# A change to a kernel

A Trainium2 kernel in Tile. Each change is traced through the code before it is run; then its result is given, and at the end why.

## The inputs

From the reference program:

~~~python
D_MODEL = 2048
BATCH = 1
SEQ = 256
DEPTH = 2
MIX_WIDTH = 2048
CONV_WIDTH = 1024
CONV_KERNEL = 31
MOBA_HEADS = 8
MOBA_HEAD_DIM = 128
MOBA_WIDTH = MOBA_HEADS * MOBA_HEAD_DIM
MOBA_BLOCK = 256
MOBA_TOPK = 3
MOBA_QCHUNK = 32
EVEN_IN = 3 * CONV_WIDTH + 4 * MOBA_WIDTH
DSA_HEADS = 16
DSA_HEAD_DIM = 128
DSA_WIDTH = DSA_HEADS * DSA_HEAD_DIM
Q_LORA = 512
KV_LORA = 256
IDX_HEADS = 16
IDX_DIM = 64
DSA_TOPK_MAX = 256
DSA_QCHUNK = 128
ODD_IN = Q_LORA + KV_LORA + IDX_DIM + IDX_HEADS + DSA_WIDTH
N_EVEN = (DEPTH + 1) // 2
N_ODD = DEPTH // 2
EPS = 1e-6
DEPTH_2 = 1
CHUNK = 64
GDN_HEAD_DIM = 128
GDN_WIDTH = D_MODEL // 2
GDN_HEADS = GDN_WIDTH // GDN_HEAD_DIM
SC_WIDTH = D_MODEL - GDN_WIDTH
GDN_CONV = 4
SC_CONV = 3
FFN_CONV = 3
N_MEM = 256
XATTN_HEADS = 4
XATTN_HEAD_DIM = D_MODEL // XATTN_HEADS
D_FF = ((8 * D_MODEL // 3 + 255) // 256) * 256
N_MIX_IN = 4 * GDN_WIDTH + 2 * GDN_HEADS + 3 * SC_WIDTH
_drawn_inputs = setup_inputs
def setup_inputs(seed=0):
    out = dict(first_inputs(seed))
    for name, value in second_inputs(seed + 1).items():
        if name != "x":
            out[name + "_2"] = value
    return out
def setup_inputs(seed=0):
    import zlib
    import numpy as np
    out = dict(_drawn_inputs(seed))
    spreads = {}
    factors = {'even_norm': 7.387,
     'even_b_glu': 8.0,
     'even_b_dw': 5.939,
     'even_conv_ln_g': 8.0,
     'even_conv_ln_b': 8.0,
     'even_b_pw': 6.928,
     'odd_norm': 4.069,
     'odd_q_norm': 5.566,
     'odd_kv_norm': 8.0,
     'odd_ik_ln_g': 5.506,
     'odd_ik_ln_b': 6.53,
     'mix_norm_2': 3.703,
     'gdn_out_norm_2': 34.821,
     'xattn_norm_2': 8.0,
     'mem_norm_2': 8.0,
     'ffn_norm_2': 21.149,
     'final_norm_2': 7.853}
    for name, (base, spread) in spreads.items():
        noise = np.random.default_rng([zlib.crc32(name.encode()), seed]).standard_normal(out[name].shape)
        drawn = base * np.exp(spread * noise) if base else spread * noise
        out[name] = jnp.asarray(drawn.astype(out[name].dtype))
    for name, factor in factors.items():
        out[name] = (out[name] * factor).astype(out[name].dtype)
    return out
~~~

## The kernel

This version passes the check below. Parts that the changes do not touch are left out, as marked.

~~~python
from collections import deque
from contextlib import ExitStack
import numpy as np
import concourse.bass as bass
from concourse import mybir
F32 = mybir.dt.float32
F32R = mybir.dt.float32r
AF = mybir.ActivationFunctionType
OP = mybir.AluOpType
AX = mybir.AxisListType
P = 128
T = 256
# ... lines 13 to 23 left out
VOFF = {}
# ... lines 25 to 29 left out
def masks():
    i = np.arange(P)
    same = lambda b: (i[:, None] // b) == (i[None, :] // b)
    row, col = i[:, None], i[None, :]
    causal = np.where(col <= row, 0.0, NEG)
    causal384 = np.concatenate([causal, np.zeros((P, P)), causal], 1)
    utri = (row <= col).astype(np.float64)
    mincl = np.where(row <= col, 0.0, NEG)
    up = []
    for b in (16, 32, 64):
        up.append((same(2 * b) & ((row // b) % 2 == 0) & ((col // b) % 2 == 1)).astype(np.float64))
    c0 = np.concatenate([np.eye(P), causal384], 1).astype(np.float32)
    c1 = np.concatenate([utri, np.ones((P, P)), mincl, same(16).astype(np.float64)] + up, 1).astype(np.float32)
    return c0, c1
def units(w):
    k, m = w.shape
    return w.reshape(k // P, P, m // P, P).transpose(2, 0, 1, 3).reshape(-1, P, P)
def pack(u, n=UNITS):
    return np.ascontiguousarray(u.reshape(-1, n, P, P).transpose(0, 2, 1, 3).reshape(-1, P, n * P))
def pack_wide(w, nk=2):
    k, m = w.shape
    return np.ascontiguousarray(
        w.reshape(k // (P * nk), nk, P, m // 512, 512).transpose(3, 0, 2, 1, 4).reshape(-1, P, nk * 512))
def cols(v):
    return v.reshape(-1, P).T
def feature_major(a):
    return np.ascontiguousarray(a.T.reshape(-1, P, a.shape[0]).transpose(1, 0, 2))
def layout(i):
    even_in = i["even_w_in"][0]
    odd_in = i["odd_w_in"][0]
    odd_in = np.concatenate([odd_in[:, :848], np.zeros((2048, 48), np.float32), odd_in[:, 848:]], 1)
    mix_in = i["w_mix_in_2"][0]
    mix_in = np.concatenate(
        [mix_in[:, :4096], mix_in[:, 4112:], mix_in[:, 4096:4112], np.zeros((2048, 112), np.float32)], 1)
    def late_first(w):
        return np.concatenate([w[1024:], w[:1024]], 0)
    def last_last(w):
        return np.concatenate([w[1024:1920], w[:1024], w[1920:]], 0)
    qb = units(i["odd_w_qb"][0]).reshape(8, 2, 4, P, P)
    uk = np.stack([units(i["odd_w_uk"][0, h].T) for h in range(16)]).reshape(8, 2, 2, P, P)
    uv = i["odd_w_uv"][0].reshape(8, 2, 2, P, P).transpose(0, 2, 1, 3, 4).reshape(8, 4, P, P)
    heads = np.concatenate([uv, np.concatenate([qb, uk], 2).reshape(8, 12, P, P)], 1)
    taps = lambda w: w.T.reshape(-1, P, w.shape[0]).transpose(1, 0, 2).reshape(P, -1)
    v = {
# ... lines 74 to 77 left out
        "ik_g": np.concatenate([i["odd_ik_ln_g"][0]] * 2)[:, None],
        "ik_b": np.concatenate([i["odd_ik_ln_b"][0]] * 2)[:, None],
# ... lines 80 to 82 left out
        "a_log": np.broadcast_to(i["gdn_a_log_2"][0], (P, 8)),
        "dt_bias": np.broadcast_to(i["gdn_dt_bias_2"][0], (P, 8)),
# ... lines 85 to 87 left out
    c0, c1 = masks()
    return {
        "x": feature_major(i["x"][0]), "mem": feature_major(i["mem_2"][0]),
        "vec": np.ascontiguousarray(np.concatenate([v[n] for n, _ in VEC], 1)),
        "c0": c0, "c1": c1,
        "even_in": pack(units(np.concatenate([even_in[:, :5120], even_in[:, 6144:]], 1))),
        "even_v": pack_wide(even_in[:, 5120:6144]), "even_pw": pack(units(i["even_w_pw"][0])),
        "even_out": pack(units(late_first(i["even_w_out"][0]))),
        "odd_in": pack(units(odd_in)), "odd_iq": pack(units(i["odd_w_iq"][0])),
        "odd_heads": pack(heads.reshape(-1, P, P)), "odd_out": pack(units(i["odd_w_out"][0])),
        "mix_in": pack(units(mix_in)), "mix_out": pack(units(last_last(i["w_mix_out_2"][0]))),
        "xq": pack(units(i["w_xq_2"][0])), "xk": pack(units(i["w_xk_2"][0])), "xv": pack_wide(i["w_xv_2"][0]),
        "xo": pack(units(i["w_xo_2"][0])), "up": pack(units(i["w_ffn_up_2"][0])),
        "down": np.concatenate([pack_wide(w) for w in np.split(i["w_ffn_down_2"][0], 2)]),
        "gain2": np.ascontiguousarray(np.broadcast_to(i["final_norm_2"], (P, 2048))),
    }
class XT:
    def __init__(self, ap=None):
        self.ap, self.done = ap, set()
    def parts(self, i):
        return self.ap[:, i, :T], self.ap[:, i, T:]
class Program:
    AHEAD = 3
    RAW = 5
    CONV = 1.45
    def __init__(self, nc, tc, ctx, d, out):
        self.nc, self.tc, self.ctx, self.d, self.out = nc, tc, ctx, d, out
        pool = lambda name, bufs=1, **k: ctx.enter_context(tc.tile_pool(name=name, bufs=bufs, **k))
        self.const = pool("const")
        self.ring = pool("ring")
        self.big = pool("big")
        self.tmp = pool("tmp")
        self.psum = pool("psum", space=bass.MemoryType.PSUM)
        self.tasks, self.bg, self.credit, self.rate = [], deque(), 0.0, 0
        self.evs, self.r_ok, self.one = [], True, False
# ... lines 123 to 126 left out
    def name(self, s):
        self.n += 1
        return f"{s}_{self.n}"
    def t(self, pool, tag, shape, bufs=1, dt=F32):
        return pool.tile(list(shape), dt, tag=tag, name=self.name(tag), bufs=bufs)
    def ps(self, tag="sd", bufs=4):
        return self.psum.tile([P, 512], F32, tag=tag, name=self.name(tag), bufs=bufs)
    def v(self, name, i=0, n=1):
        o, _ = VOFF[name]
# ... lines 136 to 143 left out
    def split_hi(self):
        hi = self.t(self.ring, "hi", (P, 1024), bufs=self.AHEAD + 2, dt=F32R)
        self.nc.scalar.activation(hi, self.raws[len(self.high)], AF.Copy)
        self.high.append(hi)
    def split(self):
# ... lines 149 to 151 left out
        lo = self.t(self.ring, "lo", (P, 1024), bufs=self.AHEAD + 1, dt=F32R)
        self.nc.vector.tensor_sub(lo, self.raws.pop(n), self.high[n].bitcast(F32))
        self.half.append((self.high[n], lo))
        self.load()
    def unit(self, width=1):
        n, o = divmod(self.uo, 8)
        last = len(self.plan)
        while len(self.half) < min(n + 1 + self.AHEAD, last):
            self.split()
        if o >= 4 and len(self.high) < min(n + 2 + self.AHEAD, last):
            self.split_hi()
        self.uo += width
        hi, lo = self.half[n]
        if n:
            self.half[n - 1] = self.high[n - 1] = None
        s = slice(o * P, (o + width) * P)
        return hi[:, s], lo[:, s]
    def sub(self):
        for e in list(self.evs):
            if (self.r_ok or not e[1]) and next(e[0], True):
                self.evs.remove(e)
        self.credit = self.credit + self.rate if self.bg else 0.0
        while self.bg and self.credit >= 1:
            self.credit -= 1
            g = self.bg.popleft()
            if next(g, True) is None:
                self.bg.insert(min(1, len(self.bg)), g)
        for g in list(self.tasks):
            if next(g, True):
                self.tasks.remove(g)
    @staticmethod
    def pause(n):
        for _ in range(n):
            yield
    def until(self, ready):
        while not ready():
            self.sub()
    def mtile(self, xt, nk, ev, r=False, every=4):
        mm = self.nc.tensor.matmul
        one = self.one
        ps = self.ps("mm", 3)
        if one:
            ps = ps[:, :T]
        def high(i, hi):
            if one:
                mm(ps, hi, xt.parts(i)[0], start=i == 0, stop=False)
                mm(ps, hi, xt.parts(i)[1], start=False, stop=False)
            else:
                mm(ps, hi, xt.ap[:, i, :], start=i == 0, stop=False)
        def low(i, lo):
            mm(ps[:, :T], lo, xt.parts(i)[0], start=False, stop=i == nk - 1)
        for i in range(0, nk, 2):
            pair = range(i, min(i + 2, nk))
            w = []
            for j in pair:
                self.until(lambda: j in xt.done)
                w.append(self.unit())
                high(j, w[-1][0])
            for j, (_, lo) in zip(pair, w):
                low(j, lo)
            if (i + 2) % every == 0 and i + 2 < nk:
                self.sub()
        self.evs.append((ev(ps), r))
        self.sub()
    def wide(self, xt, nk, width, ev, ts=(0, 1), bank=("mm", 3)):
        mm = self.nc.tensor.matmul
        n = width * P
        def step(ps, t, k, hi, lo):
            a, b = (xt.ap[:, k, o + t * P:o + (t + 1) * P] for o in (0, T))
            mm(ps[:, :n], a, hi, start=k == 0, stop=False)
            mm(ps[:, :n], b, hi, start=False, stop=False)
            mm(ps[:, :n], a, lo, start=False, stop=k == nk - 1)
        if nk * width <= 8:
            w = []
            for k in range(nk):
                self.until(lambda: k in xt.done)
                w.append(self.unit(width))
            for t in range(2):
                ps = self.ps("o", 1) if t else self.ps("mm", 3)
                for k in range(nk):
                    step(ps, t, k, *w[k])
                ev(t, ps)
        else:
            ps = {t: self.ps(*bank) for t in ts}
            for k in range(nk):
                self.until(lambda: k in xt.done)
                hi, lo = self.unit(width)
                for t in ts:
                    step(ps[t], t, k, hi, lo)
                if k < nk - 1:
                    self.sub()
            for t in ts:
                ev(t, ps[t])
        self.sub()
    def merge(self, ps, out=None, r=False):
# ... lines 247 to 264 left out
    def hilo(self, xt, k, y):
        h = xt.ap[:, k, :T]
        self.nc.scalar.activation(h, y, AF.Copy)
        yield
        self.nc.vector.tensor_sub(xt.ap[:, k, T:], y, h.bitcast(F32))
# ... lines 270 to 280 stand in the diff
        self.acc = [self.t(self.tmp, f"acc{j}", (P, T), 1) for j in range(n)]
        self.summed = 0
    def fin_x(self, m, ps, xt, gain, scales=(None,)):
        nc = self.nc
        x = self.x[:, m, :]
        nc.vector.tensor_add(x, ps[:, :T], x)
        nc.vector.tensor_add(x, ps[:, T:], x)
        yield
        if xt is not None:
            h = xt.ap[:, m, :T]
            nc.scalar.activation(h, x, AF.Copy, scale=gain)
        sq = []
        for j, s in enumerate(scales):
            sq.append(self.acc[j] if m == 0 else self.t(self.tmp, f"sq{j}", (P, T), 1))
            nc.scalar.activation(sq[j], x, AF.Square, **({} if s is None else {"scale": s}))
        yield
        if xt is not None:
            nc.vector.scalar_tensor_tensor(xt.ap[:, m, T:], x, gain, h.bitcast(F32), op0=OP.mult, op1=OP.subtract)
            xt.done.add(m)
        if m:
            for a, q in zip(self.acc, sq):
                nc.vector.tensor_add(a, a, q)
        self.summed += 1
    def rsqrt_mean(self, out, ps, n):
        self.nc.vector.tensor_scalar(out, ps, 1.0 / n, EPS, op0=OP.mult, op1=OP.add)
        self.power(out, out)
    def make_r(self):
        nc = self.nc
        self.r_ok = False
# ... lines 310 to 319 stand in the diff
            self.bcast_row(ps, c[:, 2 + t:3 + t], t)
        self.r = self.t(self.tmp, "r", (P, T), 2)
        nc.scalar.activation(self.r, ps[:, :T], AF.Copy)
        self.r_ok = True
    def make_r2(self):
        nc = self.nc
        self.r_ok = False
# ... lines 327 to 338 stand in the diff
        self.rsqrt_mean(c[:, 4:6], c[:, 0:2], 2048)
        yield
        nc.vector.tensor_mul(c[:, 4:6], c[:, 4:6], c[:, 2:4])
        yield
        ps = self.ps()
# ... lines 344 to 352 left out
        for m in range(16):
            yield
            x = self.x[:, m, :]
            nc.vector.scalar_tensor_tensor(x, x, self.v("final_norm", m), r1, op0=OP.mult, op1=OP.mult)
    def attn_head(self, pool, qt, kt, vt, mask, scales, done):
        nc = self.nc
        mm = nc.tensor.matmul
        ps = self.ps()
        mm(ps[:, 0:P], qt[:, 0:P], kt[:, 0:P], start=True, stop=True)
        mm(ps[:, P:384], qt[:, P:T], kt, start=True, stop=True)
        s = self.t(pool, "s", (P, 384), 2)
        c = self.t(pool, "sc", (P, 8), 2)
        halves = (slice(0, P), slice(P, 384))
        for t, h in enumerate(halves):
            nc.vector.scalar_tensor_tensor(s[:, h], ps[:, h], scales[t], mask[:, h], op0=OP.mult, op1=OP.add)
        for t, h in enumerate(halves):
            nc.vector.tensor_reduce(c[:, t:t + 1], s[:, h], axis=AX.X, op=OP.max, negate=True)
        yield
        for t, h in enumerate(halves):
# ... lines 372 to 374 left out
        for t, h in enumerate(halves):
            nc.vector.tensor_scalar(s[:, h], s[:, h], c[:, 4 + t:5 + t], None, op0=OP.mult)
        yield from self.pause(3)
        ps = self.ps()
        for j in range(3):
# ... lines 380 to 386 stand in the diff
        yield from done(ps)
    def setup(self):
        nc = self.nc
        self.x = self.big.tile([P, 16, T], F32, tag="x", name="x")
# ... lines 391 to 399 stand in the diff
        x, dx = self.x, self.d["x"]
        part = lambda a, n: (x[:, a:a + n, :], dx[:, a:a + n, :])
        nc.sync.dma_start(self.vec[:, :16], self.d["vec"][:, :16])
# ... lines 403 to 413 left out
        nc.sync.dma_start(c0, self.d["c0"])
    def new_xt(self, pool=None, tag="xt", n=16, bufs=2):
        return XT(self.t(pool or self.big, tag, (P, n, 2 * T), bufs, F32R))
    def square_sum(self, acc, x, scratch):
        nc = self.nc
        sq = scratch.ap[:, 0:8, :].bitcast(F32).rearrange("p m (h t) -> p (m h) t", h=2)
        for j in range(4):
            yield from self.pause(3)
# ... lines 422 to 427 left out
        nc.vector.tensor_add(acc, sq[:, 0, :], sq[:, 1, :])
    def first_xt(self):
        nc = self.nc
        xt = self.new_xt()
        self.start_norm()
        for j in range(4):
            for m in range(4 * j, 4 * j + 4):
                g = self.v("even_norm", m)
                nc.scalar.activation(xt.ap[:, m, :T], self.x[:, m, :], AF.Copy, scale=g)
                nc.vector.scalar_tensor_tensor(xt.ap[:, m, T:], self.x[:, m, :], g, xt.ap[:, m, :T].bitcast(F32),
                                               op0=OP.mult, op1=OP.subtract)
                xt.done.add(m)
# ... lines 440 to 447 left out
    def even(self, xt):
        nc = self.nc
        with self.tc.tile_pool(name="even", bufs=1) as pool:
            u = self.t(pool, "u", (P, 8, T + 30))
            nc.gpsimd.memset(u[:, :, 0:30], 0.0)
            y = [self.t(pool, "y", (P, 4, T), 3) for _ in range(2)]
            sga = self.t(pool, "sga", (P, 8, T))
            val = self.t(pool, "val", (P, 2, 1024))
            yt = self.new_xt()
            w = lambda i, j: self.v("w_dw", i * 31 + j)
            convs = [0]
            def conv(i):
                a = y[i // 4][:, i % 4, :]
                nc.vector.tensor_scalar(a, u[:, i, 0:T], w(i, 0), self.v("b_dw", i), op0=OP.mult, op1=OP.add)
                yield
                for j in range(1, 31):
                    nc.vector.scalar_tensor_tensor(a, u[:, i, j:j + T], w(i, j), a, op0=OP.mult, op1=OP.add)
# ... lines 465 to 472 left out
            def ev_val(i, ps):
# ... lines 474 to 476 left out
                nc.vector.scalar_tensor_tensor(u[:, i, 30:], z, self.v("b_glu", i), sg.pop(i), op0=OP.add, op1=OP.mult)
                self.bg.append(conv(i))
# ... lines 479 to 483 left out
            def ln():
# ... lines 485 to 487 left out
                def total(a, b):
                    yield
                    nc.vector.tensor_add(u[:, 0:4, 0:T], a, b)
                    nc.vector.tensor_add(u[:, 0:2, 0:T], u[:, 0:2, 0:T], u[:, 2:4, 0:T])
# ... lines 492 to 501 stand in the diff
                    self.bcast_row(ps, c[:, t:t + 1], t)
                for j in range(4):
                    a = y[j // 2][:, 2 * (j % 2):2 * (j % 2) + 2, :]
                    nc.vector.tensor_sub(a, a, ps[:, None, :T].to_broadcast([P, 2, T]))
                for j in range(2):
# ... lines 507 to 515 stand in the diff
                for t in range(2):
                    self.bcast_row(ps, c[:, 4 + t:5 + t], t)
                for j in range(4):
# ... lines 519 to 526 left out
                lo = []
                xp.parts = lambda i: (hi[:, i, :], lo[i // 4][:, i % 4, :])
# ... lines 529 to 531 left out
                for j in range(2):
                    lo.append(self.t(pool, "y", (P, 4, T), 3, F32R))
                    nc.vector.tensor_sub(lo[j], y[j], hi[:, 4 * j:4 * j + 4, :].bitcast(F32))
                    xp.done.update(range(4 * j, 4 * j + 4))
# ... lines 536 to 541 left out
            def ev_bg(h, ps):
# ... lines 543 to 546 left out
                self.tasks.append(head(h, g))
            def head(h, g):
                q, k = (hd.pop((h, w)) for w in ("q", "k"))
                def done(ps):
# ... lines 551 to 553 left out
                    yield from self.hilo(yt, h, o)
# ... lines 555 to 564 left out
            for i in range(8):
                self.mtile(xt, 16, lambda ps: ev_gt(i, ps), True)
                self.mtile(xt, 16, lambda ps: ev_val(i, ps), True)
            rs = self.t(pool, "rs", (P, 2))
            nc.vector.tensor_scalar(rs, self.rc[:, 2:4], 128.0 ** -0.5, None, op0=OP.mult)
            rs = [rs[:, 0:1], rs[:, 1:2]]
            rv = [self.rc[:, 2 + t:3 + t] for t in range(2)]
            self.tasks.append(ln())
# ... lines 573 to 575 left out
            for i in range(8):
                self.mtile(xt, 16, lambda ps: ev_gate(i, ps), True)
            for h in range(8):
                if h > 2:
                    self.mtile(xt, 16, lambda ps: ev_q(h, ps))
                self.mtile(xt, 16, lambda ps: ev_k(h, ps), True)
                self.mtile(xt, 16, lambda ps: ev_bg(h, ps), True)
            self.one = True
            for i in range(8):
                self.mtile(xp, 8, lambda ps: ev_pw(i, ps))
            self.one = False
            return self.out_proj(yt, "odd_norm")
    def odd(self, xt, gain):
        nc = self.nc
        mm = nc.tensor.matmul
        with self.tc.tile_pool(name="odd", bufs=1) as pool:
            yt = self.new_xt()
            cq = [self.t(pool, "sg", (P, T), 12) for _ in range(4)]
            ckv = [self.t(pool, "sg", (P, T), 12) for _ in range(2)]
# ... lines 595 to 602 left out
            def norm(src, n, dst, gain, acc):
                for j in range(n):
                    sq = acc if j == 0 else self.t(self.tmp, "sq0", (P, T), 1)
                    nc.scalar.activation(sq, src[j], AF.Square)
# ... lines 607 to 616 stand in the diff
                for t in range(2):
                    self.bcast_row(ps, c[:, 2 + t:3 + t], t)
                for j in range(n):
                    nc.vector.scalar_tensor_tensor(src[j], src[j], self.v(gain, j), ps[:, :T],
                                                   op0=OP.mult, op1=OP.mult)
# ... lines 622 to 624 left out
            def ev_cq(m, ps):
                yield from self.merge(ps, out=cq[m], r=True)
                if m == 3:
                    self.tasks.append(norm(cq, 4, cqx, "q_norm", self.t(pool, "s", (P, T), 2)))
            def ev_ckv(m, ps):
                yield from self.merge(ps, out=ckv[m], r=True)
                if m == 1:
                    self.tasks.append(norm(ckv, 2, ckx, "kv_norm", self.t(pool, "s", (P, T), 2)))
            def ev_ik(ps):
                z = yield from self.merge(ps, out=self.t(pool, "pt", (P, T), 2), r=True)
                self.tasks.append(ik_norm(z))
            def ik_norm(z):
                yield
                ps = self.ps()
                for t in range(2):
                    nc.tensor.transpose(ps[:, t * P:(t + 1) * P], z[:, t * P:(t + 1) * P], self.ident)
# ... lines 641 to 645 left out
                nc.vector.tensor_scalar(iw, a[:, :, 64:80], (16 * 64) ** -0.5, None, op0=OP.mult)
                nc.vector.tensor_reduce(c[:, 0:2], a[:, :, 0:64], axis=AX.X, op=OP.add)
                nc.vector.tensor_scalar(c[:, 0:2], c[:, 0:2], 1.0 / 64, None, op0=OP.mult)
# ... lines 649 to 654 left out
                self.rsqrt_mean(c[:, 4:6], c[:, 2:4], 64)
# ... lines 656 to 675 left out
            def gates(*hs):
                for h in hs:
                    self.mtile(xt, 16, lambda ps: ev_gate(h, ps), True)
# ... lines 679 to 682 left out
            def index(j, iq):
# ... lines 684 to 700 left out
                if j == 7:
                    self.bg.append(topk())
            def topk():
                c = self.t(pool, "top", (P, 16))
                nc.vector.scalar_tensor_tensor(score, self.causal, LOW / NEG, score, op0=OP.mult, op1=OP.add)
                for _ in range(8):
# ... lines 707 to 711 left out
                nc.vector.tensor_scalar(mask, score, 2 * LOW, NEG, op0=OP.is_gt, op1=OP.mult)
                nc.vector.tensor_add(mask, mask, self.causal)
                ok.add("mask")
# ... lines 715 to 717 left out
            def head(h, e, v):
                for _ in range(2 + 2 * e):
                    yield
                q, k = hd.pop((h, "q")), hd.pop((h, "k"))
                def done(ps):
# ... lines 723 to 725 left out
                    nc.vector.scalar_tensor_tensor(o, ps[:, :T], 0.5, sg.pop(h), op0=OP.mult, op1=OP.mult)
                    yield
                    yield from self.hilo(yt, h, o)
                vs = [v[:, t, e * P:(e + 1) * P] for t in range(2)]
                yield from self.attn_head(pool, q, k, vs, mask, (128.0 ** -0.5,) * 2, done)
            for m in range(4):
                self.mtile(xt, 16, lambda ps: ev_cq(m, ps), True)
            for m in range(2):
                self.mtile(xt, 16, lambda ps: ev_ckv(m, ps), True)
            self.mtile(xt, 16, ev_ik, True)
            self.rate = 1
            gates(0, 1, 2)
            for j in range(8):
                self.until(lambda: "ik" in ok and scored[0] >= j - 2)
# ... lines 740 to 746 stand in the diff
                self.wide(ckx, 2, 2, lambda t, ps: nc.scalar.activation(v[:, t, :], ps[:, :T], AF.Copy))
                self.one = True
                for h in (2 * j, 2 * j + 1):
                    self.mtile(cqx, 4, lambda ps: ev_q(h, "q", ps))
                    self.mtile(ckx, 2, lambda ps: ev_q(h, "k", ps))
# ... lines 752 to 760 stand in the diff
        with self.tc.tile_pool(name="mix", bufs=1) as pool:
            c1 = self.t(pool, "c1", (P, 7 * P))
            nc.sync.dma_start(c1, self.d["c1"])
            utri, every, mincl, near = (c1[:, P * j:P * (j + 1)] for j in range(4))
            up = c1[:, 4 * P:].rearrange("p (l c) -> p l c", l=3)
            dram = self.ctx.enter_context(self.tc.tile_pool(name="blocks", bufs=2, space=bass.MemoryType.DRAM))
            yt = self.new_xt()
# ... lines 768 to 774 left out
            def ev_ba(ps):
                z = yield from self.merge(ps, out=self.t(pool, "og", (P, T)), r=True)
                self.tasks.append(gates(z))
            def gates(z):
                yield
                ps = self.ps()
                for t in range(2):
                    nc.tensor.transpose(ps[:, t * P:(t + 1) * P], z[:, t * P:(t + 1) * P], self.ident)
                ab = self.t(pool, "ab", (P, 2, 16))
                e = self.t(pool, "gtmp", (P, 4, 16))
                e0, e1, e2, e3 = (e[:, j, :].rearrange("p (t h) -> p t h", t=2) for j in range(4))
                for t in range(2):
                    nc.vector.tensor_copy(ab[:, t, :], ps[:, t * P:t * P + 16])
                    nc.vector.tensor_add(e1[:, t, :], ab[:, t, 8:16], self.v("dt_bias", 0, 8))
                yield
                nc.scalar.activation(e0, ab[:, :, 0:8], AF.Exp, scale=-1.0)
                nc.scalar.activation(e3[:, 0, :], self.v("a_log", 0, 8), AF.Exp)
                nc.vector.scalar_tensor_tensor(e2, e1, -1.0, e1, op0=OP.mult, op1=OP.max)
                yield
                nc.scalar.activation(e2, e2, AF.Exp, scale=-1.0)
                nc.scalar.activation(e2, e2, AF.Ln, bias=1.0)
                nc.vector.tensor_scalar(e0, e0, 1.0, None, op0=OP.add)
                nc.vector.reciprocal(beta, e0)
                yield
                nc.vector.scalar_tensor_tensor(e1, e1, 0.0, e2, op0=OP.max, op1=OP.add)
                for t in range(2):
                    nc.vector.scalar_tensor_tensor(gcol[:, t, :], e1[:, t, :], -1.0, e3[:, 0, :],
                                                   op0=OP.mult, op1=OP.mult)
                yield from self.pause(3)
                ps = self.ps()
                g = gcol.rearrange("p t h -> p (t h)")
                mm(ps[:, 0:16], utri, g, start=True, stop=True)
                mm(ps[:, 16:32], every, g, start=True, stop=True)
                nc.vector.tensor_copy(gate[:, 1, :], ps[:, 0:16])
                nc.vector.tensor_sub(gate[:, 2, :], ps[:, 16:32], gate[:, 1, :])
                yield
                ok.append(True)
            state, ok = {}, []
            def causal_conv(z, w, n, y):
                nc.scalar.activation(y, z[:, 3:], AF.Copy, scale=w(n - 1))
                yield
                for j in range(n - 2, -1, -1):
                    o = 3 - (n - 1 - j)
                    nc.vector.scalar_tensor_tensor(y, z[:, o:o + T], w(j), y, op0=OP.mult, op1=OP.add)
# ... lines 819 to 822 left out
            def ev_qkv(h, e, ps):
# ... lines 824 to 831 left out
                qk, vf, _ = state[h]
                nc.scalar.activation((qk[:, :T], qk[:, T:], vf)[e], y, AF.Silu)
                if e == 2:
                    self.tasks.append(head(h))
# ... lines 836 to 838 left out
                g = self.t(pool, "sz", (P, T), 4)
                nc.scalar.activation(g, z, AF.Silu)
                state[h][2] = g
# ... lines 842 to 848 stand in the diff
                qk, vf, _ = state[h]
                wide = [slice(T + t * P, T + (t + 1) * P) for t in range(2)]
                c = self.t(pool, "hc", (P, 24), 5)
                pt, pq = self.ps(), self.ps()
                for t in range(2):
                    nc.tensor.transpose(pt[:, halves[t]], qk[:, wide[t]], self.ident)
                    nc.tensor.transpose(pq[:, halves[t]], qk[:, halves[t]], self.ident)
                for t in range(2):
                    nc.tensor.transpose(pt[:, wide[t]], vf[:, halves[t]], self.ident)
# ... lines 858 to 861 left out
                nc.vector.tensor_scalar(c[:, 0:4], c[:, 0:4], EPS, None, op0=OP.add)
# ... lines 863 to 869 left out
                for t in range(2):
                    nc.vector.scalar_tensor_tensor(ends[:, t, :], pg[:, halves[t]], gcum[:, t, h:h + 1], mincl,
                                                   op0=OP.subtract, op1=OP.add)
# ... lines 873 to 876 left out
                nc.vector.tensor_mul(c[:, 8:10], c[:, 8:10], beta[:, :, h])
                nc.vector.tensor_mul(c[:, 10:12], c[:, 2:4], c[:, 6:8])
                nc.vector.tensor_scalar(c[:, 14:16], c[:, 4:6], P ** -0.5, None, op0=OP.mult)
# ... lines 880 to 886 stand in the diff
                    pk = self.ps()
                    n = 2 * T - t * T
                    mm(pk[:, :n], qk[:, wide[t]], both[:, :, t * P:], start=True, stop=True)
                    nc.vector.scalar_tensor_tensor(
# ... lines 891 to 893 left out
                        op0=OP.mult, op1=OP.mult)
# ... lines 895 to 899 left out
                if x == 0:
                    first[h // 2] = self.t(pool, "first", (P, 4, 16), 2)
                nc.vector.tensor_reduce(first[h // 2][:, 2 * x:2 * x + 2, :],
                                        tmp.rearrange("p t (g i) -> p t i g", i=16), axis=AX.X, op=OP.add)
                state[h] += [m, vb, c, kk]
                if x == 1:
                    self.tasks.append(invert(h // 2))
                    for j in (h - 1, h):
                        self.tasks.append(solve(j))
            def invert(n):
# ... lines 910 to 912 left out
                w, xt_ = (self.t(pool, f"blk{j}", (32, T), 1) for j in range(2))
# ... lines 914 to 916 left out
                nc.gpsimd.dma_start(a.rearrange("x p i -> p x i"), first.pop(n))
                nc.gpsimd.dma_start(w, rows(a))
                yield from self.pause(5)
# ... lines 920 to 934 left out
            def solve(h):
# ... lines 936 to 997 left out
                mm(po[:, P:T], m[:, P:T], out[0], start=True, stop=False)
                mm(po[:, P:T], m[:, 512:512 + P], out[1], start=False, stop=True)
                lanes[lane] = True
                held.remove(h)
                for t, s in enumerate(halves):
# ... lines 1003 to 1007 left out
                nc.vector.tensor_scalar(c[:, 16:18], c[:, 16:18], 1.0 / P, EPS, op0=OP.mult, op1=OP.add)
# ... lines 1009 to 1013 left out
                for t, s in enumerate(halves):
                    nc.scalar.activation(og[:, s], po[:, s], AF.Copy, scale=c[:, 20 + t:21 + t])
                yield from self.pause(3)
                ps = self.ps()
                for s in halves:
                    nc.tensor.transpose(ps[:, s], og[:, s], self.ident)
                y = og
                nc.vector.scalar_tensor_tensor(y, ps[:, :T], self.v("out_norm"), state.pop(h)[2],
                                               op0=OP.mult, op1=OP.mult)
                busy["o"] = False
                yield
                yield from self.hilo(yt, 7 + h, y)
            sc = {}
            def ev_sc(i, e, ps):
                if e == 0:
                    sc[i] = yield from self.merge(ps, out=self.t(pool, "scc", (P, T), 1), r=True)
                elif e == 1:
                    z = padded()
                    y = yield from self.merge(ps, r=True)
                    while i not in sc:
                        yield
                    nc.vector.tensor_mul(z[:, 3:], y, sc[i])
                    yield
                    sc[i] = self.t(pool, "scy", (P, T), 1)
# ... lines 1038 to 1047 stand in the diff
                if kind == "h":
                    for e in range(3):
                        self.mtile(xt, 16, lambda ps: ev_qkv(i, e, ps), True)
                elif kind == "z":
                    self.mtile(xt, 16, lambda ps: ev_z(i, ps), True)
                else:
                    for e in range(3):
                        self.mtile(xt, 16, lambda ps: ev_sc(i, e, ps), True)
            return self.out_proj(yt, "xattn_norm")
    @staticmethod
# ... lines 1058 to 1063 left out
    def cross(self, xt):
        nc = self.nc
        mm = nc.tensor.matmul
        scale = 512.0 ** -0.5
        with self.tc.tile_pool(name="cross", bufs=1) as pool:
# ... lines 1069 to 1072 left out
            q = self.t(pool, "q", (P, 16, T))
            ready = []
            def mem_norm():
# ... lines 1076 to 1085 stand in the diff
                for t in range(2):
                    self.bcast_row(ps, c[:, 2 + t:3 + t], t)
                r = self.t(pool, "macc", (P, T), 2)
                nc.vector.tensor_copy(r, ps[:, :T])
                for m in range(16):
                    nc.vector.scalar_tensor_tensor(mem[:, m, :], mem[:, m, :], self.v("mem_norm", m), r,
                                                   op0=OP.mult, op1=OP.mult)
# ... lines 1093 to 1095 left out
            self.tasks.append(mem_norm())
            def ev_q(m, ps):
                yield from self.merge(ps, out=q[:, m, :], r=True)
            for m in range(16):
                self.mtile(xt, 16, lambda ps: ev_q(m, ps), True)
            yt = self.new_xt()
            val, probs = [], {}
            def weigh(h, kt):
                yield from self.pause(2)
                ps = self.ps()
                for t in range(2):
                    for j in range(4):
                        mm(ps[:, t * T:(t + 1) * T], q[:, 4 * h + j, t * P:(t + 1) * P], kt[:, j, :],
# ... lines 1109 to 1111 left out
                nc.vector.tensor_reduce(c[:, 0:2], ps.rearrange("p (t k) -> p t k", t=2), axis=AX.X, op=OP.max)
                nc.vector.tensor_scalar(c[:, 0:2], c[:, 0:2], -scale, None, op0=OP.mult)
# ... lines 1114 to 1118 left out
                for t in range(2):
                    nc.vector.tensor_scalar(p[:, t, :], p[:, t, :], c[:, 4 + t:5 + t], None, op0=OP.mult)
                yield from self.pause(2)
                ps = self.ps()
                for k in range(2):
                    for t in range(2):
                        nc.tensor.transpose(ps[:, k * T + t * P:k * T + (t + 1) * P], p[:, t, k * P:(k + 1) * P], self.ident)
# ... lines 1126 to 1155 left out
    def ffn(self, xt):
        nc = self.nc
        with self.tc.tile_pool(name="ffn", bufs=1) as pool:
# ... lines 1159 to 1186 left out
            def turn():
# ... lines 1188 to 1190 left out
                for g in range(4):
                    for t in range(2):
                        yield from self.pause(3)
                        ps = self.ps()
                        for j in range(4):
                            nc.tensor.transpose(ps[:, j * P:(j + 1) * P], self.x[:, 4 * g + j, t * P:(t + 1) * P],
                                                self.ident)
                        nc.scalar.activation(y[:, t, group(g)], ps, AF.Copy)
            def add(t, g, ps, last):
# ... lines 1200 to 1208 left out
            def leave(t):
                s = c[:, 8 + t:9 + t]
                nc.vector.tensor_reduce(s, c[:, 4 * t:4 * t + 4], axis=AX.X, op=OP.add)
                self.rsqrt_mean(s, s, 2048)
                yield
                for g in range(4):
# ... lines 1215 to 1217 left out
                    else:
                        nc.vector.tensor_scalar(a, a, s, None, op0=OP.mult)
                    (nc.sync if t else nc.gpsimd).dma_start(self.out[:, t, group(g)], a)
            self.tasks.append(turn())
            for half in range(2):
                hid = self.new_xt(pool, "hid", 22, 1)
                for k in range(22):
                    for e in range(2):
                        self.mtile(xt, 16, lambda ps: ev_up(half * 22 + k, e, hid, k, ps), True)
                for g, ts in [(g, (0, 1)) for g in range(4 - half)] + [(3, (0,)), (3, (1,))][:2 * half]:
                    self.wide(hid, 22, 4, lambda t, ps: self.evs.append((add(t, g, ps, half), False)), ts, ("sd", 4))
            self.until(lambda: not self.evs)
    def out_proj(self, yt, gain_name, gain=None, scales=None):
        nxt = self.new_xt()
        self.start_norm(1 if scales is None else 2)
        for m in range(16):
            g = self.v(gain_name, m) if gain is None else gain[:, m:m + 1]
            sc = (None,) if scales is None else (None, scales(m))
            self.mtile(yt, 16, lambda ps: self.fin_x(m, ps, nxt, g, sc), every=2 if m == 0 else 4)
        return nxt
    def run(self):
        plan = self.plan
        blk = lambda n, *bs: plan.extend((n, 2 * b + h) for b in bs for h in range(2))
        blk("even_in", 24, 25, 26)
        for i in range(8):
            blk("even_in", 8 + i, i)
        blk("even_v", *range(8))
        blk("even_in", *range(16, 24))
        for h in range(8):
            blk("even_in", *(24 + h,)[h < 3:], 32 + h, 40 + h)
        blk("even_pw", *range(4))
# ... lines 1249 to 1259 stand in the diff
            if kind == "h":
                blk("mix_in", i, 8 + i, 16 + i)
            elif kind == "z":
                blk("mix_in", 24 + i)
            else:
                blk("mix_in", 40 + i, 48 + i, 32 + i)
        blk("mix_out", *range(16))
        blk("xq", *range(16))
        blk("xk", *range(16))
        blk("xv", *range(16))
        blk("xo", *range(16))
        for half in range(2):
            for k in range(22):
                blk("up", half * 22 + k, 44 + half * 22 + k)
# ... lines 1274 to 1276 left out
        xt = self.first_xt()
        xt = self.even(xt)
        self.tasks.append(self.make_r())
        gain = self.t(self.const, "g12", (P, 16))
        self.nc.vector.tensor_mul(gain, self.v("final_norm", 0, 16), self.v("mix_norm", 0, 16))
        xt = self.odd(xt, gain)
        self.tasks.append(self.make_r2())
        xt = self.mix(xt)
        self.tasks.append(self.make_r())
        xt = self.cross(xt)
        self.tasks.append(self.make_r())
# ... lines 1288 to 1303 left out
~~~

## The check

Each version is built for the chip and then run in the instruction-level simulator with its race detector on. The run must end, and the outputs must be finite and agree with the reference within bounds. A version can fail by a data race, a semaphore race, a deadlock, NaN or inf, wrong values, a read of memory that it has not written, or a refusal by the build. The simulator fills memory that was never written with NaN and refuses most reads of bytes that still belong to an earlier tile. Tile gives a tile its slot at its first write; tiles of one tag take their slots in the order in which the code first writes them, while other ready work may be reordered; a deadlock over slots is found when the kernel is built. The race detector takes semaphore waits and drains, with what follows from them, as order. Queue order serves between TensorE's matmuls and transposes, except in the row-tile case below; on another engine it does not order a compute instruction's write after an earlier compute instruction's read, whatever the distance. It also counts as data races, when nothing orders them, two engines on one PSUM bank and 32-partition quadrant, reads included; two matmuls from different row tiles of one tiling mode into one bank and quadrant; and two Pool instructions in which different Q7 cores both read or both write the same 16 partitions, the cores being counted from each operand's start partition. A wait on an engine's compute instruction covers its earlier compute instructions. Most reads of SBUF or PSUM bytes last written under another tensor's name are refused, padding included.

## Change 1, to the kernel above

~~~diff
--- before.py
+++ after.py
@@ -270,11 +270,13 @@
         xt.done.add(k)
     def bcast_row(self, out, col, t):
         self.nc.tensor.transpose(out[:, t * P:(t + 1) * P], col.to_broadcast([P, P]), self.ident)
-    def col_sums(self, out, c0, tiles):
-        for t in range(2):
-            for j, a in enumerate(tiles):
-                self.nc.tensor.matmul(out[:, c0 + t:c0 + t + 1], a[:, t * P:(t + 1) * P], self.ones,
-                                      start=j == 0, stop=j == len(tiles) - 1)
+    def sums(self, out, tiles):
+        ps = self.ps()
+        n = 2 * len(tiles)
+        for j, a in enumerate(tiles):
+            for t in range(2):
+                self.nc.tensor.transpose(ps[:, (2 * j + t) * P:(2 * j + t + 1) * P], a[:, t * P:(t + 1) * P], self.ident)
+        self.nc.vector.tensor_reduce(out, ps[:, :n * P].rearrange("p (j f) -> p j f", j=n), axis=AX.X, op=OP.add)
     def power(self, out, a):
         self.nc.gpsimd.tensor_tensor(out=out, in0=a, in1=self.mhalf[:, :a.shape[-1]], op=OP.pow)
     def start_norm(self, n=1):
@@ -310,10 +312,9 @@
         while self.summed < 16:
             yield
         yield from self.pause(2)
-        ps = self.ps()
-        self.col_sums(ps, 0, self.acc[:1])
         c = self.rc = self.t(self.tmp, "rc", (P, 8), 3)
-        self.rsqrt_mean(c[:, 2:4], ps[:, 0:2], 2048)
+        self.sums(c[:, 0:2], self.acc[:1])
+        self.rsqrt_mean(c[:, 2:4], c[:, 0:2], 2048)
         yield from self.pause(3)
         ps = self.ps()
         for t in range(2):
@@ -327,12 +328,9 @@
         while self.summed < 16:
             yield
         yield from self.pause(2)
-        ps = self.ps()
-        self.col_sums(ps, 0, self.acc[:1])
-        self.col_sums(ps, 2, self.acc[1:])
         c = self.t(self.tmp, "rc", (P, 8), 3)
-        nc.vector.tensor_copy(c[:, 6:8], ps[:, 2:4])
-        self.rsqrt_mean(c[:, 2:4], ps[:, 0:2], 2048)
+        self.sums(c[:, 4:8], self.acc)
+        self.rsqrt_mean(c[:, 2:4], c[:, 4:6], 2048)
         yield
         nc.vector.tensor_mul(c[:, 0:2], c[:, 2:4], c[:, 2:4])
         nc.vector.tensor_mul(c[:, 0:2], c[:, 0:2], c[:, 6:8])
@@ -380,7 +378,7 @@
             nc.tensor.transpose(ps[:, j * P:(j + 1) * P], s[:, j * P:(j + 1) * P], self.ident)
         pt = self.t(pool, "pt", (P, 384), 2)
         nc.scalar.activation(pt, ps[:, :384], AF.Copy)
-        yield from self.pause(2)
+        yield from self.pause(3)
         ps = self.ps()
         mm(ps[:, :T], vt[0], pt[:, :T], start=True, stop=False)
         mm(ps[:, P:T], vt[1], pt[:, T:], start=False, stop=True)
@@ -391,9 +389,7 @@
         self.vec = self.const.tile([P, NVEC], F32, name="vec")
         c0 = self.const.tile([P, 512], F32, name="c0")
         self.ident, self.causal = c0[:, :P], c0[:, P:]
-        self.ones = self.const.tile([P, 1], F32, name="ones")
         self.mhalf = self.const.tile([P, 8], F32, name="mhalf")
-        nc.gpsimd.memset(self.ones, 1.0)
         nc.gpsimd.memset(self.mhalf, -0.5)
         warm = self.t(self.tmp, "rc", (P, 8), 3)
         nc.scalar.activation(warm, self.mhalf, AF.Copy)
@@ -492,10 +488,9 @@
                     nc.vector.tensor_add(u[:, 4, 0:T], u[:, 0, 0:T], u[:, 1, 0:T])
                     yield from self.pause(4)
                 yield from total(*y)
-                ps = self.ps()
-                self.col_sums(ps, 0, [u[:, 4, 0:T]])
                 c = self.t(pool, "lnc", (P, 8), 1)
-                nc.vector.tensor_scalar(c[:, 0:2], ps[:, 0:2], 1.0 / 1024, None, op0=OP.mult)
+                self.sums(c[:, 0:2], [u[:, 4, 0:T]])
+                nc.vector.tensor_scalar(c[:, 0:2], c[:, 0:2], 1.0 / 1024, None, op0=OP.mult)
                 yield
                 ps = self.ps()
                 for t in range(2):
@@ -507,9 +502,8 @@
                     yield
                     nc.scalar.activation(u[:, 4 * j:4 * j + 4, 0:T], y[j], AF.Square)
                 yield from total(u[:, 0:4, 0:T], u[:, 4:8, 0:T])
-                ps = self.ps()
-                self.col_sums(ps, 0, [u[:, 4, 0:T]])
-                self.rsqrt_mean(c[:, 4:6], ps[:, 0:2], 1024)
+                self.sums(c[:, 2:4], [u[:, 4, 0:T]])
+                self.rsqrt_mean(c[:, 4:6], c[:, 2:4], 1024)
                 yield
                 yield
                 ps = self.ps()
@@ -607,10 +601,9 @@
                     if j:
                         nc.vector.tensor_add(acc, acc, sq)
                 yield from self.pause(3)
-                ps = self.ps()
-                self.col_sums(ps, 0, [acc])
                 c = self.t(self.tmp, "rc", (P, 8), 3)
-                self.rsqrt_mean(c[:, 2:4], ps[:, 0:2], n * P)
+                self.sums(c[:, 0:2], [acc])
+                self.rsqrt_mean(c[:, 2:4], c[:, 0:2], n * P)
                 yield
                 yield
                 ps = self.ps()
@@ -740,7 +733,7 @@
                 self.one = True
                 self.mtile(cqx, 4, lambda ps: ev_iq(j, ps))
                 self.one = False
-            gates(3, 4, 5, 6)
+            gates(3, 4, 5, 6, 7)
             self.until(lambda: "mask" in ok)
             for j in range(8):
                 v = self.t(pool, "v", (P, 2, T), 2)
@@ -752,9 +745,11 @@
                 self.one = False
                 for e in range(2):
                     self.tasks.append(head(2 * j + e, e, v))
-                gates(7 + j)
-            gates(15)
+                gates(*self.odd_gates(j))
             return self.out_proj(yt, None, gain, lambda m: self.v("final_norm", m))
+    @staticmethod
+    def odd_gates(j):
+        return (8 + j,) if j < 4 else () if j == 4 else (7 + j,) if j < 7 else (14, 15)
     def mix(self, xt):
         nc = self.nc
         mm = nc.tensor.matmul
@@ -842,7 +837,7 @@
             held, solved, lanes, busy = set(), set(), [True, True], {"o": False}
             first, inverse = {}, {}
             def head(h):
-                yield from self.pause(4)
+                yield from self.pause(5)
                 while not ok or len(held) == 4:
                     yield
                 held.add(h)
@@ -880,7 +875,7 @@
                 vb = self.t(pool, "vb", (P, T), 4)
                 for t in range(2):
                     nc.vector.tensor_scalar(vb[:, halves[t]], pt[:, wide[t]], c[:, 10 + t:11 + t], None, op0=OP.mult)
-                yield from self.pause(2)
+                yield from self.pause(3)
                 both = qk.rearrange("p (w t) -> p w t", w=2)
                 m = self.t(pool, "m", (P, 6 * P), 4)
                 for t in range(2):
@@ -1038,10 +1033,11 @@
                     yield from causal_conv(z, lambda j: self.v("sc_conv", i * 3 + j), 3, sc[i])
                 else:
                     z = yield from self.merge(ps, r=True)
-                    yield
-                    yield
+                    if i < 7:
+                        yield from self.pause(2)
                     nc.vector.tensor_mul(z, z, sc.pop(i))
-                    yield
+                    if i < 7:
+                        yield
                     yield from self.hilo(yt, i if i < 7 else 15, z)
             self.mtile(xt, 16, ev_ba, True)
             for kind, i in self.mix_order():
@@ -1076,10 +1072,9 @@
                 acc = self.t(pool, "macc", (P, T), 2)
                 yield from self.square_sum(acc, mem, self.new_xt())
                 yield from self.pause(4)
-                ps = self.ps()
-                self.col_sums(ps, 0, [acc])
                 c = self.t(self.tmp, "rc", (P, 8), 3)
-                self.rsqrt_mean(c[:, 2:4], ps[:, 0:2], 2048)
+                self.sums(c[:, 0:2], [acc])
+                self.rsqrt_mean(c[:, 2:4], c[:, 0:2], 2048)
                 yield
                 yield
                 ps = self.ps()
@@ -1249,11 +1244,10 @@
         blk("even_out", *range(16))
         blk("odd_in", *range(10))
         blk("odd_iq", 0, 1)
-        blk("odd_in", *range(10, 14))
+        blk("odd_in", *range(10, 15))
         for j in range(8):
             blk("odd_heads", j)
-            blk("odd_in", 14 + j)
-        blk("odd_in", 22)
+            blk("odd_in", *(7 + h for h in self.odd_gates(j)))
         blk("odd_out", *range(16))
         blk("mix_in", 56)
         for kind, i in self.mix_order():
~~~

### Trace

1. Hunks in order.
 - `col_sums` becomes `sums`: one `sd` PSUM tile, transposes, then a VectorE `tensor_reduce` into SBUF.
 - `make_r`: `rc` columns 0:2. `make_r2`: `rc` columns 4:8.
 - `attn_head`: pause 2→3 between the `pt` copy and the value matmuls.
 - `setup`: `ones` and its memset go.
 - `ln`: `lnc` columns 0:2 and 2:4. `norm` and `mem_norm`: `rc` columns 0:2.
 - `odd`: gate 7 moves before the head loop; `odd_gates(j)` replaces `7 + j` and the final 15.
 - mix `head`: pauses 4→5 and 2→3.
 - `ev_sc` e=2: yields dropped for i = 7.
 - `run`: the plan follows the gates.

2. `sums` arithmetic. Each transpose puts `a[:, t*P:(t+1)*P]` into columns `(2j+t)*P`, so partition = token and free = feature row. The reduce over X of the [P, n, P] view gives out[token, 2j+t]. With one tile n = 2, 256 columns are read and all were written. With two tiles n = 4 and 512 columns, exactly one 2 KiB bank. Out shapes: [P,2] for one tile; `c[:, 4:8]` = [P,4] for `self.acc` of length 2 (`start_norm(2)` because `scales` is passed by `odd`). acc[0] lands in 4:6 and acc[1] in 6:8, which is what `c[:, 4:6]` and `c[:, 6:8]` read next. The values equal the old column sums.

3. Legality. The transposes are fp32 into fp32 PSUM with a 128×128 identity, as the Trainium skill's TensorE page describes (data and identity, output in PSUM). VectorE has one PSUM input and writes fp32 to SBUF, which is allowed. GpSimd `pow` sees only SBUF: `rsqrt_mean` first writes `out` on VectorE from `c`, then runs `pow` on it. Each Q7 core keeps its own 16 partitions. No accumulation group is open in the tile, so cleared written-bits harm nothing. The reduce follows both transposes by a tracked dependency, so no bank is shared at one time.

4. Columns of `c`. `make_r2`: 4:8 written, 2:4 from 4:6, 0:2 = square of 2:4, times 6:8, then 4:6 overwritten by `rsqrt_mean(c[:, 4:6], c[:, 0:2], 2048)`. Its reader of the old 4:6 was earlier, and everything is tracked. The final 0:2, 2:4, 4:6 and 6:8 hold what they held before. `ln`: 0:2 sum, scaled in place, broadcast; 2:4 is new scratch; 4:6 the result. `norm`, `mem_norm`, `make_r`: 0:2 is scratch and 2:4 is broadcast. `self.rc[:, 2:4]` in `even` is unchanged. Sources: in `ln`, `u[:, 4, 0:T]` is written by `total` immediately before, both times.

5. Slots for `sums`. It takes one `sd` tile, as `col_sums`' caller did, and frees it at the reduce. `rc` tiles are first written in the same order as before. The removed `ones` has no printed user left; omitted lines cannot be checked.

6. Gates. `odd_gates`: j=0..3 → 8, 9, 10, 11; j=4 → none; j=5 → 12; j=6 → 13; j=7 → 14, 15. With 0–2 and 3–7 this is 0..15 once each. Plan: gate h uses block 7+h. range(10,15) serves 3..7; then 15, 16, 17, 18, none, 19, 20, 21 and 22. The loop order matches the plan order, so no weights slip.

7. Is a gate ready when its head pops it? Head 13 is appended at j=6 before gate 13. That gate's mtile makes 4 `sub` calls, while head 13 waits 4, then 1, 3 and 3 yields, so `done` starts on tick 12. Gate 15 follows 8 subs and its event begins on the 8th. The merge length is omitted, but head 15 formerly reached `done` on tick 11 with the same gate order, and the added pause only gives more room. Gates 7–11 come earlier, or at the same place, relative to their heads.

8. `sg` slots (12). Gate 8 makes at most 9 live gates, gate 9 at most 10, gate 10 at most 11. Gate 11 at most 12 even if nothing were popped, and by then heads 0–3 have finished. `cq` and `ckv` are consumed by `norm`, which needs no gate. At gate 6 the wait for a `cq` slot was there before. No cycle.

9. Does the missing gate at j=4 crowd `v` (2 slots)? Each j body makes 1 + 4 = 5 subs before its heads. After heads 6, 7: 4 subs (gate 11), 5 subs (j=4), then v5's first write, after 9 ticks. The `v3` reads come at tick 10 (head 6) and 12 (head 7). So the code writes v5 before it traces the last reads of v3. The v5 copy must wait for those matmuls. Do they need anything behind v5? Head 7's value matmuls need `pt` (tick 9, already traced), v3, and an `sd` slot. The `sd` tiles first written earlier belong to heads 6 and 7, none reading v5. v5's sources sit in `mm` and `o`, which heads never use. Other ready work can go first, so the wait resolves. The tile objects differ, so dependencies stay correct. After heads 8, 9 there are 0 + 5 + 4 = 9 subs before v6 and the same argument holds.

10. `s` and `pt` (2 each) with heads 8, 9 appended at tick 9 and 10, 11 at tick 14. s(8) 12, s(9) 14, transposes 16 and 18; s(10) 17 and s(11) 19 follow them. pt(8) 16 is read at 19; pt(9) 18 is read at 21; pt(10) is written at 21, after head 9 in list order. No inversion. q/k tiles of heads 10, 11 may be written while head 9 is pending (score at tick 14). Their depth is omitted, but head 9's score needs neither those tiles nor `mm`, so waiting cannot form a printed cycle.

11. Even heads are at least 8 subs apart (`h <= 2`: two mtiles of 4). `pt` lives 3 ticks, so two slots suffice.

12. Mix pauses. `held` still caps heads at 4, matching `m` and `vb` with 4 buffers; `c` has 5. The 2→3 pause comes after the `vb` reads of `pt` and before the `pk` allocation, and the 4→5 one before `head` takes any tile, so no extra `sd` tile is held. Depths of some other tags are omitted.

13. `ev_sc`, i = 7. Could e=2 multiply by `sc[7]` before `causal_conv` has written it fully? That would give wrong values. Say the merge takes M yields for both e=1 and e=2 (same arguments). e=1 starts at sub 0: multiply at M, ScalarE copy at M+1, first tap at M+2, second at M+3 even with a yield per tap. e=2 starts 4 subs later: multiply at M+4. `sc.pop(7)` is therefore traced after the last tap, by one tick. `hilo` right after the multiply is ordinary tracked data flow.

14. Weighing. No fault was found. The riskiest access is i = 7's `nc.vector.tensor_mul(z, z, sc.pop(i))`, closed by the four subs of the e=2 mtile against the conv loop over two taps. Next is v5's early first write, closed by the value matmuls needing only `pt`, v3 and an `sd` slot. Residual doubt lies in omitted tag depths and yields. The forecast is a pass.

Verdict before the run: it passes the check (chance of passing: 86 in 100).

### Result

The version deadlocked.

~~~text
DeadlockException: Deadlock detected!
Tile v_1171_6509 (needed by I-6521, InstActivation from kernel.py::740) is waiting for a slot of tag 'v' of pool 'odd' (bufs=2); all of that tag's slots are held by v_1107_6218, v_1148_6402.
Tile raw_1185_6561 (needed by I-6562, InstDMACopy from kernel.py::141) is waiting for a slot of tag 'raw' of pool 'ring' (bufs=5); all of that tag's slots are held by raw_1132_6328, raw_1139_6361, raw_1150_6405, raw_1162_6463, raw_1173_6512.
Tile mm_1190_6581 (needed by I-6582, InstMatmult from kernel.py::197) is waiting for a slot of tag 'mm' of pool 'psum' (bufs=3); all of that tag's slots are held by mm_1174_6514, mm_1178_6536, mm_1183_6558.
If the tiles on a line above must be live at the same time, raise bufs= for their tag or give some of them another tag.
  line 1295, in kernel: build(nc, a)
  line 1287, in build: with tile.TileContext(nc) as tc, ExitStack() as ctx:
~~~

## Trying a fix

The copy of v5 (`v_1171`) finds both `v` slots held by v3 (`v_1107`) and v4 (`v_1148`); `raw` and `mm` back up behind it. `odd_gates(4)` is empty, so v5's copy is traced 4 + 5 = 9 subs after heads 6 and 7 are appended; with a gate it would be 13. Head 7's printed yields put its `pt` copy on tick 9 and its reads of v3 on tick 12; the message's numbering (6530 to 6535 fit three transposes, a copy and two tiles) makes 10 and 13 likely, through one left-out yield. That `pt` copy then likely stands behind I-6521 on ScalarE, which waits for the reads it feeds. v6 against v4 has the same 0 + 5 + 4. A repair must supply the four missing subs; at j = 4 they serve both, without another buffer.

~~~diff
--- before.py
+++ after.py
@@ -747,4 +747,7 @@
                     self.tasks.append(head(2 * j + e, e, v))
                 gates(*self.odd_gates(j))
+                if not self.odd_gates(j):
+                    for _ in range(4):
+                        self.sub()
             return self.out_proj(yt, None, gain, lambda m: self.v("final_norm", m))
     @staticmethod
~~~

Every v(j) that reuses the slot of v(j-2) now follows 13 subs, for v5 and v6 too. That is the spacing at which v2, v3 and v4 got through, so head 7's and head 9's value matmuls are traced before the copy that needs their slot. Gate order, weight plan and space stay as they are. The margin is zero ticks, and the mix part's new pauses and the shortened `ev_sc` were hidden behind this deadlock; a pass is still more likely. Chance of passing: 82 in 100.

The patched version passed the check.

The run confirms that four subs at j = 4 clear the deadlock, and v6's equal shortage with it; it does not confirm the left-out yield, which was a guess, and the version was not run on a chip. The patch cures the fault and keeps the gates as changed, but those subs have no gate projection between them. "A repair must supply the four missing subs" is too strong: a third `v` buffer was another way, untried. "The margin is zero ticks" holds only with the guessed yield; the printed ones leave one.

## Why change 1 failed

The rule comes from slot order together with each engine's written order, which this kernel fixes with `tc.manual_schedule()`: with two `v` slots, the last readers of v(j-2) must be traced before the copy into v(j), unless those readers need nothing queued behind that copy. Nothing in the code states this. Before the change `gates(7 + j)` in each head-loop body gave 4 + 5 + 4 = 13 subs, and the shorter pause put head 7's last reads one tick earlier.

On a chip. The build stops while the instructions are being ordered, so no program exists and nothing reaches a chip.

The trace in hindsight. Step 9 went wrong. It counted 9 against 10 and 12 correctly by the printed yields, but took `pt` "(tick 9, already traced)" as settled although lines 372 to 374 of `attn_head` are left out and may hold a yield. It then closed with "Other ready work can go first, so the wait resolves". That reordering was assumed, not shown for this kernel. It also argued that "v5's sources sit in `mm` and `o`, which heads never use", but heads need not use `mm`: TensorE and ScalarE serve both heads and projections, and what stands behind a stalled copy can stall with it. The same count for v6 (5 + 4 = 9) was excused alike.

Step 10's "waiting cannot form a printed cycle" likewise looked only at tiles, not at shared engines. Step 14 repeated the error by naming v5's early write as closed. The blocked instruction inside a head cannot be pinned, since part of `attn_head` is left out. The sums, gate indices and plan order in steps 2 to 6 stand, and the patched version passed with them unchanged.

To carry over. When a change removes projections that gave deferred head tasks their turns, or adds yields inside those tasks, recount the `sub` calls between a head's append and the first write of the tile that reuses its `v` slot. If that write comes before the old tile's last reader, treat the wait as a likely deadlock unless the `mm` tiles it keeps and the engines shared with the readers are shown free.
